# A change to a kernel

A Trainium2 kernel in Tile. Each change is traced through the code before it is run; then its result is given, and at the end why.

## The inputs

From the reference program:

~~~python
D_MODEL = 1024
BATCH = 1
SEQ = 512
DEPTH = 1
DEC_BATCH = 8
DEC_SEQ = 8
PAST_LEN = 4096
PAGE_SIZE = 128
CHUNK = 128
GM_WIDTH = D_MODEL
GM_GROUPS = 8
GM_GROUP_DIM = GM_WIDTH // GM_GROUPS
RET_HEADS = 8
RET_DK = D_MODEL // RET_HEADS
RET_DV = 2 * RET_DK
RET_QK = RET_HEADS * RET_DK
RET_V = RET_HEADS * RET_DV
D_FF = 2816
N_MOD = 9
EPS = 1e-6
ROPE_BASE = 10000.0
IN_SIZES = (GM_WIDTH, GM_WIDTH, RET_QK, RET_QK, RET_V, RET_V, D_MODEL, D_MODEL)
IN_COLS = sum(IN_SIZES)
SPLIT_POINTS = tuple(int(s) for s in np.cumsum(IN_SIZES)[:-1])
kernel_name = "hybrid_gmlp_retention_macaron_adaln_step"
_drawn_inputs = setup_inputs
def setup_inputs(seed: int = 0) -> dict:
    key = jax.random.key(seed)
    ks = jax.random.split(key, 32)
    f32 = jnp.float32
    def nrm(k, shape, scale):
        return jax.random.normal(k, shape, f32) * scale
    def gain(k, shape):
        return 1.0 + 0.02 * jax.random.normal(k, shape, f32)
    return {
        "x_prompt": nrm(ks[0], (BATCH, SEQ, D_MODEL), 1.0),
        "x_sample": nrm(ks[1], (DEC_BATCH, DEC_SEQ, D_MODEL), 1.0),
        "state_ret": nrm(ks[2], (DEPTH, DEC_BATCH, RET_HEADS, RET_DK, RET_DV), 0.5),
        "c_prompt": nrm(ks[3], (BATCH, D_MODEL), 1.0),
        "c_sample": nrm(ks[4], (DEC_BATCH, D_MODEL), 1.0),
        "w_ada": nrm(ks[5], (DEPTH, D_MODEL, N_MOD * D_MODEL), 0.5 * D_MODEL ** -0.5),
        "b_ada": nrm(ks[6], (DEPTH, N_MOD * D_MODEL), 0.01),
        "n1_g": gain(ks[7], (DEPTH, D_MODEL)),
        "w1_gate": nrm(ks[8], (DEPTH, D_MODEL, D_FF), D_MODEL ** -0.5),
        "w1_up": nrm(ks[9], (DEPTH, D_MODEL, D_FF), D_MODEL ** -0.5),
        "w1_down": nrm(ks[10], (DEPTH, D_FF, D_MODEL), D_FF ** -0.5),
        "nm_g": gain(ks[11], (DEPTH, D_MODEL)),
        "w_in": nrm(ks[12], (DEPTH, D_MODEL, IN_COLS), D_MODEL ** -0.5),
        "gm_ln_g": gain(ks[13], (DEPTH, GM_WIDTH)),
        "gm_ln_b": nrm(ks[14], (DEPTH, GM_WIDTH), 0.01),
        "gm_ws": nrm(ks[15], (DEPTH, GM_GROUPS, CHUNK, CHUNK), CHUNK ** -0.5),
        "gm_bs": gain(ks[16], (DEPTH, GM_GROUPS, CHUNK)),
        "w_a": nrm(ks[17], (DEPTH, GM_WIDTH, D_MODEL), GM_WIDTH ** -0.5),
        "w_b": nrm(ks[18], (DEPTH, RET_V, D_MODEL), RET_V ** -0.5),
        "w_o": nrm(ks[19], (DEPTH, D_MODEL, D_MODEL), D_MODEL ** -0.5),
        "n2_g": gain(ks[20], (DEPTH, D_MODEL)),
        "w2_gate": nrm(ks[21], (DEPTH, D_MODEL, D_FF), D_MODEL ** -0.5),
        "w2_up": nrm(ks[22], (DEPTH, D_MODEL, D_FF), D_MODEL ** -0.5),
        "w2_down": nrm(ks[23], (DEPTH, D_FF, D_MODEL), D_FF ** -0.5),
        "final_g": gain(ks[24], (D_MODEL,)),
    }
def setup_inputs(seed=0):
    import zlib
    import numpy as np
    out = dict(_drawn_inputs(seed))
    spreads = {}
    factors = {'n1_g': 8.0,
     'gm_ln_g': 20.668,
     'gm_ln_b': 43.274,
     'gm_bs': 172.276,
     'n2_g': 23.904,
     'final_g': 23.395,
     'w_b': 3.228}
    for name, (base, spread) in spreads.items():
        noise = np.random.default_rng([zlib.crc32(name.encode()), seed]).standard_normal(out[name].shape)
        drawn = base * np.exp(spread * noise) if base else spread * noise
        out[name] = __import__('jax').numpy.asarray(drawn.astype(out[name].dtype))
    for name, factor in factors.items():
        out[name] = (out[name] * factor).astype(out[name].dtype)
    return out
~~~

## The kernel

This version passes the check below. Parts that the changes do not touch are left out, as marked.

~~~python
from contextlib import ExitStack
import concourse.bass as bass
import concourse.tile as tile
from concourse import bass_utils, mybir
from concourse.masks import make_identity
from concourse._compat import with_exitstack
F32 = mybir.dt.float32
F32R = mybir.dt.float32r
AF = mybir.ActivationFunctionType
ALU = mybir.AluOpType
PSUM = bass.MemoryType.PSUM
DRAM = bass.MemoryType.DRAM
P = 128
D = 1024
KC = D // P
NP = 512
NB = 8
LS = 8
NS = NB * LS
T = NP + NS
H = T // 2
FF = 2816
FC = FF // P
HEADS = 8
DV = 256
EPS = 1e-6
NT = 5
# ... lines 28 to 42 stand in the diff
    count = [0]
# ... lines 44 to 65 stand in the diff
    def load_w(src, k0, kc, c0, cols, eng=None):
        return split_w(load_raw(src, k0, kc, c0, cols), eng)
    def split(hi, lo, src):
        ACT.copy(out=hi, in_=src)
        DVE.tensor_tensor(out=lo, in0=src, in1=hi.bitcast(F32), op=ALU.subtract)
    class Chained:
        def __init__(self, eng):
            self.eng, self.on, self.last = eng, False, None
# ... lines 74 to 90 left out
    side = []
    def start(gen, delay=0.0):
        side.append([gen, delay])
        return gen
    def tick(us):
        for s in list(side):
            s[1] -= us
            while s in side and s[1] <= 0:
                try:
                    s[1] += next(s[0])
                except StopIteration:
                    side.remove(s)
    def finish(*gens):
        for s in list(side):
            if not gens or s[0] in gens:
                for _ in s[0]:
                    pass
# ... lines 108 to 114 stand in the diff
    ones = cst.tile([P, P], F32, name="ones")
    POOL.memset(ones, 1.0)
    onesr = cst.tile([P, P], F32R, name="onesr")
    POOL.tensor_copy(out=onesr, in_=ones)
    epsT = cst.tile([P, 1], F32, name="epsT")
    POOL.memset(epsT, EPS)
# ... lines 121 to 129 stand in the diff
    ss = cst.tile([P, 2, NT], F32, name="ss")
    POOL.memset(ss, 1.0)
# ... lines 132 to 138 stand in the diff
    ACT.on = True
    ACT.activation(out=c9, in_=c9, func=AF.Silu)
    psc = bank()
    for k in range(KC):
        PE.transpose(psc[:, k * 9:(k + 1) * 9], in_=c9[:, k, :], identity=ident[0:9, 0:9])
    DVE.tensor_copy(out=cs[:, :, 0:9], in_=psc[:, 0:72].rearrange("p (k c) -> p k c", c=9))
    def ada_mm(ps, k, w):
        g = k % 4
        PE.matmul(
# ... lines 148 to 154 stand in the diff
        for j in range(4):
            PE.transpose(p2[:, j * P:(j + 1) * P], in_=M[:, j * P:(j + 1) * P], identity=ident)
        t = tp.tile([P, 4, 9], F32, tag="m", name=nm("m"), bufs=2)
        DVE.tensor_reduce(
            out=t, in_=p2.rearrange("p (j g x) -> p j x g", j=4, g=4)[:, :, 0:9, :],
            axis=mybir.AxisListType.X, op=ALU.add,
        )
        DVE.tensor_tensor(out=dst, in0=t if len(dst.shape) == 3 else t.rearrange("p (m j) c -> p m j c", m=2),
# ... lines 163 to 181 stand in the diff
        yield pause
# ... lines 183 to 189 stand in the diff
                    :, 0:2, p * 256:(p + 1) * 256],
            )
            ws.append(w)
        yield 0.0
        ps = bank()
        for k in range(KC):
# ... lines 196 to 200 left out
    def ada_rest(strips, pause):
        for s in strips:
            yield from ada_strip(s, pause)
# ... lines 204 to 211 left out
    def scaled(idx, f):
        t = cst.tile([P, KC, 9], F32, name=nm("gate"))
        DVE.tensor_scalar(out=t, in0=mT[:, idx * 8:(idx + 1) * 8, :], scalar1=f, scalar2=None, op0=ALU.mult)
        return t
    def bl(ap):
        return ap.rearrange("p (b l) -> p b l", l=LS)
    def bc(ap):
        return ap.unsqueeze(2).broadcast_to([P, NB, LS])
    class Norm:
        def __init__(self, eng=POOL):
            self.n = [0, 0]
            self.eng = eng
# ... lines 224 to 230 stand in the diff
            else:
                t = half()
                ACT.activation(out=t, in_=x[:, HALF[h]], func=AF.Square)
                (DVE if self.n[h] == KC - 1 else self.eng).tensor_tensor(
                    out=self.acc[h], in0=self.acc[h], in1=t, op=ALU.add
                )
            self.n[h] += 1
        def rstd(self, h):
            ps = bank()
            PE.matmul(ps[:, :H], lhsT=ones, rhs=self.acc[h], start=True, stop=True)
            return rsqrt(ps[:, :H], D, H)
# ... lines 242 to 245 left out
        DVE.scalar_tensor_tensor(out=t, in0=r, scalar=-0.5 / n, in1=r, op0=ALU.mult, op1=ALU.mult)
        DVE.scalar_tensor_tensor(out=t, in0=src, scalar=n * EPS, in1=t, op0=ALU.add, op1=ALU.mult)
        DVE.scalar_tensor_tensor(out=r, in0=t, scalar=1.5, in1=r, op0=ALU.add, op1=ALU.mult)
        return r
    def modulate(xs, c, h, r, g, sh, xa=None):
        w = H if h == 0 else NP - H
        o = h * H
        hh, hl = X[c]
        if xa is None:
            t = half()
            DVE.scalar_tensor_tensor(
                out=t[:, :w], in0=xs[c][:, o:o + w], scalar=g[:, c, 0:1], in1=r[:, :w], op0=ALU.mult, op1=ALU.mult
            )
        else:
            t = xa
            POOL.tensor_tensor(out=t[:, :w], in0=t[:, :w], in1=r[:, :w], op=ALU.mult)
        b = mT[:, sh * 8 + c, 0:1]
        ACT.activation(out=hh[:, o:o + w], in_=t[:, :w], func=AF.Identity, bias=b)
        DVE.scalar_tensor_tensor(
            out=hl[:, o:o + w], in0=t[:, :w], scalar=b, in1=hh[:, o:o + w].bitcast(F32),
            op0=ALU.add, op1=ALU.subtract,
# ... lines 267 to 273 stand in the diff
        for m, op in ((g[:, c0:c1, 1:9], ALU.mult), (mT[:, sh * 8 + c0:sh * 8 + c1, 1:9], ALU.add)):
            DVE.tensor_tensor(out=u4, in0=u4, in1=m.unsqueeze(3).broadcast_to([P, n, NB, LS]), op=op)
        hi, lo = XX[:, 0, c0:c1, NP:T], XX[:, 1, c0:c1, NP:T]
        ACT.copy(out=hi, in_=u)
        DVE.tensor_tensor(out=lo, in0=u, in1=hi.bitcast(F32), op=ALU.subtract)
        if hs is not None:
            ACT.copy(out=hs[:, c0:c1, 0:NS], in_=u)
            ACT.copy(out=hs[:, c0:c1, NS:P], in_=lo.bitcast(F32))
    def resid(x, ps, c, h, g):
        w = H if h == 0 else NP - H
        o = h * H
        DVE.scalar_tensor_tensor(
# ... lines 286 to 292 stand in the diff
        ps = bank() if ps is None else ps
        wh, wl = w
        for k in ks or range(kc):
            xh, xl = X[k]
            for z, (s, m) in enumerate(((wh, xh), (wh, xl), (wl, xh))):
                PE.matmul(
                    ps[:, :H], lhsT=s[:, k, c0:c0 + P], rhs=m[:, HALF[h]],
                    start=k == 0 and z == 0, stop=k == kc - 1 and z == 2,
                )
        return ps
    def block(ws, h, ks=range(KC), banks=None):
        banks = [bank() for _ in ws] if banks is None else banks
        for k in ks:
            for w, ps in zip(ws, banks):
                proj(w, X, h, ks=[k], ps=ps)
            tick(len(ws) * cost(1))
        return banks
    def warm(func):
        t = tp.tile([P, 1], F32, tag="rf", name=nm("warm"), bufs=5)
        ACT.activation(out=t, in_=epsT, func=func)
    def cost(kc):
# ... lines 314 to 319 stand in the diff
        w = H if h == 0 else NP - H
        xa = {}
        ACT.on = True
        for c in range(KC - 2, KC):
            xa[c] = half()
            ACT.activation(
                out=xa[c][:, :w], in_=xs[c][:, h * H:h * H + w], func=AF.Copy, scale=g()[:, c, 0:1]
            )
        for c in range(KC):
            modulate(xs, c, h, r, g(), sh, xa.get(c))
            if h == 1 and c in (0, SG - 1):
                modulate_samples(xs, c and SG, SG if c == 0 else KC, r, g(), sh, hs)
        ACT.on = False
        yield 0.0
    def memo(f):
        kept = []
        def get():
            if not kept:
# ... lines 338 to 401 stand in the diff
            ACT.activation(
                out=XX[0:m, 0, 6 + i, 0:512], in_=xtok[n, i], func=AF.Square, accum_out=ss[0:m, i, n:n + 1]
            )
    psS = bank()
    for c in range(KC):
        ps = bank()
        for n in range(4):
            PE.transpose(
                ps[:, n * P:(n + 1) * P], in_=xtok[n, c // 4][:, (c % 4) * P:(c % 4 + 1) * P], identity=ident
            )
        PE.transpose(
            psS[:, c * NS:(c + 1) * NS], in_=xtok[4, c // 4][:, (c % 4) * P:(c % 4 + 1) * P],
# ... lines 414 to 420 stand in the diff
    DVE.scalar_tensor_tensor(out=t5, in0=r5, scalar=-0.5 / D, in1=r5, op0=ALU.mult, op1=ALU.mult)
# ... lines 422 to 428 stand in the diff
        DVE.tensor_scalar(out=dg[0:m, 0:m], in0=ident[0:m, 0:m], scalar1=r5[0:m, n:n + 1], scalar2=None, op0=ALU.mult)
        if n % 4 == 0:
            ps = bank()
        PE.matmul(ps[:, n % 4 * P:n % 4 * P + m], lhsT=ones[0:m, :], rhs=dg[0:m, 0:m], start=True, stop=True)
        if n >= 3:
            ACT.copy(out=rowr[:, (n // 4) * NP:n * P + m], in_=ps[:, 0:n % 4 * P + m])
    r1 = [rowr[:, HALF[h]] for h in range(2)]
# ... lines 436 to 441 stand in the diff
        c0, c1 = 2 * p, 2 * p + 2
        DVE.scalar_tensor_tensor(
# ... lines 444 to 484 stand in the diff
    def rotary(ps, dst, h):
        t1, t2 = half(), half()
        DVE.tensor_tensor(out=t1, in0=ps[:, :H], in1=rope[:, 0, HALF[h]], op=ALU.mult)
        DVE.tensor_tensor(out=t2[0:64], in0=ps[64:128, :H], in1=rope[64:128, 1, HALF[h]], op=ALU.mult)
        DVE.tensor_tensor(out=t2[64:128], in0=ps[0:64, :H], in1=rope[0:64, 1, HALF[h]], op=ALU.mult)
        POOL.tensor_tensor(out=dst[:, HALF[h]], in0=t1, in1=t2, op=ALU.add)
    lg = [1.0 - 2.0 ** (-5 - i) for i in range(HEADS)]
    def project(hd):
# ... lines 493 to 495 left out
        wg = [load_w(win, 0, KC, RG0 + hd * DV + e * P, P, eng if e == 0 else DVE) for e in range(2)]
        q, k = slot([P, T]), slot([P, T])
        rg = [slot([P, T]) for _ in range(2)]
        ws = (wq, wk, wg[0], wg[1])
        def done(i, h, ps, us=cost(KC)):
            if i < 2:
                rotary(ps, (q, k)[i], h)
            else:
                ACT.activation(out=rg[i - 2][:, HALF[h]], in_=ps[:, :H], func=AF.Silu)
            tick(us)
        if hd == 0:
            for h in range(2):
                for i, ps in enumerate(block(ws[:3], h)):
# ... lines 509 to 516 stand in the diff
            for i in range(4):
                for h in range(2):
                    done(i, h, proj(ws[i], X, h))
        wv = [load_w(win, 4 * i, 4, RV0 + hd * DV, DV) for i in range(2)]
        rv = [slot([P, 2, DV]), slot([P, 2, DV])]
        rt = rts[0]
        rvs = rt.tile([P, DV], F32, tag="rvs", name=nm("rvs"), bufs=2)
        for n in range(4):
            ps = bank()
            i = 0
            for kk in range(KC):
                wh, wl = (w[:, kk % 4, :] for w in wv[kk // 4])
                xh, xl = (x[:, n * P:(n + 1) * P] for x in X[kk])
# ... lines 530 to 534 left out
        ps = bank()
        i = 0
        for kk in range(KC):
# ... lines 538 to 541 left out
        ACT.copy(out=sw[0:NS, :DV], in_=ps[NS:P, :DV])
        ACT.copy(out=sw[NS:P, :DV], in_=ps[0:NS, :DV])
        DVE.tensor_tensor(out=rvs, in0=ps[:, :DV], in1=sw[:, :DV], op=ALU.add)
        tick(16 * 0.109)
        return q, k, rg, rv, rvs
    def core(hd, q, k, rg, rv, rvs, OB):
        rt, selI = rts
# ... lines 549 to 555 left out
        ps = bank()
# ... lines 557 to 564 left out
        ps = bank()
        PE.matmul(ps[0:NS, 0:NS], lhsT=k[:, NP:T], rhs=q[:, NP:T], start=True, stop=True)
        scs = rt.tile([NS, NS], F32, tag="scs", name=nm("scs"), bufs=2)
        DVE.tensor_tensor(out=scs, in0=ps[0:NS, 0:NS], in1=hc[0:NS, P:P + NS], op=ALU.mult)
# ... lines 569 to 578 left out
        ps = bank()
# ... lines 580 to 591 left out
        ps = bank()
# ... lines 593 to 597 left out
        ACT.copy(out=vx, in_=rvs.unsqueeze(1).broadcast_to([P, 2, DV]))
# ... lines 599 to 613 left out
        S = []
# ... lines 615 to 617 left out
            t = rt.tile([P, DV], F32, tag="S", name=nm("S"), bufs=4)
# ... lines 619 to 637 left out
        ACT.copy(out=oi, in_=pi[:, 0:P])
# ... lines 639 to 641 left out
        for e in range(2):
            ps = bank()
            ins = [PE.matmul(ps[:, 0:NS], lhsT=rvs[0:NS, e * P:(e + 1) * P], rhs=scs, start=True, stop=False,
                             skip_group_check=True)]
# ... lines 646 to 666 left out
        DVE.tensor_tensor(out=sq[0], in0=sq[0], in1=sq[1], op=ALU.add)
        sqr = [slot([P, T], F32R) for _ in range(2)]
        split(sqr[0], sqr[1], sq[0])
        for j in range(4):
# ... lines 671 to 675 left out
            s2 = S0[j].rearrange("p b e -> p (b e)")
# ... lines 677 to 681 left out
        for _ in range(2):
# ... lines 683 to 719 left out
    def values(i):
        ws = [load_w(win, 2 * kk, 2, V0 + i * 512, 512) for kk in range(4)]
        for n in range(NT):
            ps = bank()
            for kx in range(KC):
                w = ws[kx // 2]
                if n < 4:
                    xh, xl = (x[:, n * P:(n + 1) * P] for x in X[kx])
# ... lines 728 to 743 left out
            v[n, i] = t
            tick(24 * 0.216)
    values(0)
    values(1)
    finish(prev[0])
# ... lines 749 to 755 stand in the diff
    nc.sync.dma_start(out=wraw, in_=a["gm_wsT"])
    ws8 = gp.tile([NS, 8, LS], F32, name="ws8")
    for b in range(NB):
        nc.sync.dma_start(out=ws8[b * LS:(b + 1) * LS], in_=a["gm_wsT"][0:LS, :, 0:LS])
    bs = gp.tile([P, 8, P], F32, name="bs")
# ... lines 761 to 771 left out
        DVE.bn_aggr(out=mv[0:m, n, :], in_=stats[0:m, n])
    DVE.tensor_scalar(out=var, in0=mv[:, :, 1], scalar1=EPS, scalar2=None, op0=ALU.add)
    I32 = mybir.dt.int32
    DVE.tensor_scalar(out=t5.bitcast(I32), in0=var.bitcast(I32), scalar1=1, scalar2=None, op0=ALU.logical_shift_right)
# ... lines 776 to 778 left out
    for _ in range(4):
        DVE.scalar_tensor_tensor(out=t5, in0=rs, scalar=-0.5, in1=rs, op0=ALU.mult, op1=ALU.mult)
        DVE.tensor_tensor(out=t5, in0=t5, in1=var, op=ALU.mult)
        DVE.scalar_tensor_tensor(out=rs, in0=t5, scalar=1.5, in1=rs, op0=ALU.add, op1=ALU.mult)
    DVE.tensor_tensor(out=wraw, in0=wraw, in1=gmc[:, 0:P].unsqueeze(1).broadcast_to([P, 8, P]), op=ALU.mult)
# ... lines 784 to 808 left out
    def gate_u(g):
        wu = load_w(win, 0, KC, U0 + g * P, P)
# ... lines 811 to 824 left out
    def mix(g):
        gs = slice(g % 4 * P, (g % 4 + 1) * P)
        ps = bank()
# ... lines 828 to 831 left out
        p2 = bank()
# ... lines 833 to 842 left out
        POOL.tensor_tensor(out=t, in0=t, in1=us[g], op=ALU.mult)
# ... lines 844 to 854 left out
        if g + AHEAD < 8:
            gate_u(g + AHEAD)
        else:
            gate_b(g + AHEAD - 7)
    for c in range(4, KC):
# ... lines 860 to 873 stand in the diff
            tick(cost(KC))
    for pr in ([0], [1], [2], [3], [4], [5], [6, 7]):
        W = {c: load_w(a["w_a"][0], 0, KC, c * P, P) for c in pr}
        for h in range(2):
            for c in pr:
                ps = proj(W[c], OA, h)
                t = half()
                DVE.tensor_tensor(out=t, in0=ps[:, :H], in1=sa[c][:, HALF[h]], op=ALU.mult)
# ... lines 882 to 900 stand in the diff
    def tok_part(n, cs):
        m = P if n < 4 else NS
        for c in cs:
            if c % 4 == 0:
                tok[n, c // 4] = bank()
# ... lines 906 to 908 left out
    def tok_end(n):
        m = P if n < 4 else NS
        cl = slice(n * P, n * P + m)
        ps = bank()
        PE.matmul(ps[0:m, 0:2], lhsT=n4.all[:, cl], rhs=ones[:, 0:2], start=True, stop=True)
        r = tp.tile([m, 1], F32, tag="rf", name=nm("rf"), bufs=5)
        t = tp.tile([m, 1], F32, tag="tf", name=nm("tf"), bufs=5)
        ACT.activation(out=r, in_=ps[0:m, 0:1], func=AF.Abs_reciprocal_sqrt, scale=1.0 / D, bias=epsT[0:m])
        DVE.scalar_tensor_tensor(out=t, in0=r, scalar=-0.5 / D, in1=r, op0=ALU.mult, op1=ALU.mult)
# ... lines 918 to 925 stand in the diff
                DVE.tensor_scalar(out=y, in0=tok[n, i][0:m], scalar1=r, scalar2=None, op0=ALU.mult)
            nc.sync.dma_start(out=dst[:, i * 512:(i + 1) * 512], in_=y)
    def early_tokens():
        for n in range(2):
            tok_part(n, range(KC))
            tok_end(n)
            yield 0.0
    def after2(c, h):
# ... lines 934 to 949 stand in the diff
    ("y_sample", (NB, LS, D)),
    ("ret_state_prompt", (1, 1, HEADS, P, DV)),
    ("ret_state_sample", (1, NB, HEADS, P, DV)),
    ("gmlp_v_sample", (1, NB, LS, D)),
]
_PLAIN = ["x_prompt", "x_sample", "state_ret", "w_ada", "w1_gate", "w1_up", "w1_down",
          "w_in", "gm_ln_g", "gm_ln_b", "gm_bs", "w_a", "w_b", "w_o", "w2_gate", "w2_up", "w2_down"]
def shape_constants():
# ... lines 958 to 962 left out
    rope = np.zeros((P, 2, T), f32)
# ... lines 964 to 968 left out
    scale = P ** -0.5
# ... lines 970 to 974 left out
        same = (j[None, :] // LS) == (j[:, None] // LS)
# ... lines 976 to 990 left out
def arrays_of(inputs):
    import numpy as np
    arrays = {n: np.ascontiguousarray(inputs[n]) for n in _PLAIN}
    parts = [np.asarray(inputs[n]).reshape(-1, P) for n in ("b_ada", "n1_g", "nm_g", "n2_g", "final_g")]
# ... lines 995 to 1009 left out
    for name, shape in _OUTS:
# ... lines 1011 to 1015 left out
~~~

## The check

Each version is built for the chip and then run in the instruction-level simulator with its race detector on. The run must end, and the outputs must be finite and agree with the reference within bounds. A version can fail by a data race, a semaphore race, a deadlock, NaN or inf, wrong values, a read of memory that it has not written, or a refusal by the build. The simulator fills memory that was never written with NaN and refuses most reads of bytes that still belong to an earlier tile. Tile gives a tile its slot at its first write; tiles of one tag take their slots in the order in which the code first writes them, while other ready work may be reordered; a deadlock over slots is found when the kernel is built. The race detector takes semaphore waits and drains, with what follows from them, as order. Queue order serves between TensorE's matmuls and transposes, except in the row-tile case below; on another engine it does not order a compute instruction's write after an earlier compute instruction's read, whatever the distance. It also counts as data races, when nothing orders them, two engines on one PSUM bank and 32-partition quadrant, reads included; two matmuls from different row tiles of one tiling mode into one bank and quadrant; and two Pool instructions in which different Q7 cores both read or both write the same 16 partitions, the cores being counted from each operand's start partition. A wait on an engine's compute instruction covers its earlier compute instructions. Most reads of SBUF or PSUM bytes last written under another tensor's name are refused, padding included.

## Change 1, to the kernel above

~~~diff
--- before.py
+++ after.py
@@ -28,15 +28,15 @@
 SG = 3
 WRAW = 5
 WHL = 5
-NSLOT = 30
+NSLOT = 28
+FSLOT = 12
+GROUPS = (5, 6, 5, 6)
 HALF = (slice(0, H), slice(H, T))
 @with_exitstack
 def layer_kernel(ctx: ExitStack, tc: tile.TileContext, a):
     nc = tc.nc
     PE, DVE, POOL = nc.tensor, nc.vector, nc.gpsimd
     cst = ctx.enter_context(tc.tile_pool(name="cst", bufs=1))
-    wp = ctx.enter_context(tc.tile_pool(name="wp", bufs=1))
-    sl = ctx.enter_context(tc.tile_pool(name="sl", bufs=1))
     tp = ctx.enter_context(tc.tile_pool(name="tp", bufs=1))
     pp = ctx.enter_context(tc.tile_pool(name="pp", bufs=8, space=PSUM))
     dr = ctx.enter_context(tc.tile_pool(name="dr", bufs=1, space=DRAM))
@@ -44,22 +44,26 @@
     def nm(s):
         count[0] += 1
         return f"{s}_{count[0]}"
+    now = {}
+    def pool(stack, name, side="left"):
+        return stack.enter_context(tc.tile_pool(name=nm(name), bufs=1, side=side, reuse_waits="tile"))
     def slot(shape, dt=F32):
-        return sl.tile(shape, dt, tag="c", name=nm("c"), bufs=NSLOT)
+        return now["sl"].tile(shape, dt, tag="c", name=nm("c"), bufs=now["slots"])
     def half(dt=F32, w=H):
         return tp.tile([P, w], dt, tag="h", name=nm("h"), bufs=7)
     def bank():
         return pp.tile([P, 512], F32, tag="ps", name=nm("ps"), bufs=8)
     def load_raw(src, k0, kc, c0, cols):
-        raw = wp.tile([P, kc, cols], F32, tag="wraw", name=nm("wraw"), bufs=WRAW)
+        raw = now["raw"].tile([P, kc, cols], F32, tag="wraw", name=nm("wraw"), bufs=now["raws"])
         nc.sync.dma_start(
             out=raw, in_=src[k0 * P:(k0 + kc) * P, c0:c0 + cols].rearrange("(k p) c -> p k c", p=P)
         )
         return raw
+    def high_low(shape):
+        t = now["hl"].tile([P, 2] + shape, F32R, tag="whl", name=nm("whl"), bufs=WHL)
+        return t[:, 0], t[:, 1]
     def split_w(raw, eng=None):
-        kc, cols = raw.shape[1:]
-        hi = wp.tile([P, kc, cols], F32R, tag="whi", name=nm("whi"), bufs=WHL)
-        lo = wp.tile([P, kc, cols], F32R, tag="wlo", name=nm("wlo"), bufs=WHL)
+        hi, lo = high_low(list(raw.shape[1:]))
         ACT.copy(out=hi, in_=raw)
         (eng or DVE).tensor_tensor(out=lo, in0=raw, in1=hi.bitcast(F32), op=ALU.subtract)
         return hi, lo
@@ -108,7 +112,16 @@
                 side.remove(s)
     vec = cst.tile([P, 104], F32, name="vec")
     nc.sync.dma_start(out=vec, in_=a["vec"])
-    c9 = wp.tile([9, KC, P], F32, tag="wraw", name="c9", bufs=WRAW)
+    ffn1 = ExitStack()
+    sreg, xreg, hreg, greg = ExitStack(), ExitStack(), ExitStack(), ExitStack()
+    hs = pool(sreg, "hs", "right").tile([P, KC, P], F32R, name="hs")
+    xp = pool(xreg, "xp", "right")
+    xs = [xp.tile([P, T], F32, name=nm("x1")) for _ in range(KC)]
+    early = pool(hreg, "early", "right")
+    now["raw"] = pool(ffn1, "raw")
+    XS1 = pool(ffn1, "xs1").tile([P, 2, 3, 4, H], F32R, name="xs1")
+    first = pool(greg, "first")
+    c9 = early.tile([9, KC, P], F32, name="c9")
     nc.sync.dma_start(out=c9, in_=a["c"].rearrange("r (k p) -> r k p", p=P))
     ident = cst.tile([P, P], F32, name="ident")
     make_identity(nc, ident)
@@ -121,9 +134,6 @@
     mT = cst.tile([P, 72, 9], F32, name="mT")
     XX = cst.tile([P, 2, KC, T], F32R, name="XX")
     X = [(XX[:, 0, k, :], XX[:, 1, k, :]) for k in range(KC)]
-    qdS = cst.tile([P, 2, 160], F32, name="qdS")
-    POOL.memset(qdS, 0.0)
-    rope = cst.tile([P, 2, T], F32, name="rope")
     cs = cst.tile([P, KC, 32], F32, name="cs")
     POOL.memset(cs, 0.0)
     xtok = {}
@@ -132,7 +142,7 @@
     for i in range(2):
         for n in range(NT):
             rows = P if n < 4 else NS
-            t = slot([rows, 512])
+            t = first.tile([rows, 512], F32, name=nm("xt"))
             src = a["x_prompt"][0, n * P:(n + 1) * P] if n < 4 else a["x_sample"].rearrange("b l d -> (b l) d")
             nc.sync.dma_start(out=t, in_=src[:, i * 512:(i + 1) * 512])
             xtok[n, i] = t
@@ -148,7 +158,7 @@
             ps[32 * g:32 * g + 32], lhsT=cs[:, k, :], rhs=w, start=k < 4, stop=k >= 4, tile_position=(0, 32 * g)
         )
     def ada_end(ps, dst, bias):
-        M = slot([P, 512])
+        M = now["M"]()
         ACT.copy(out=M, in_=ps)
         yield 4.0
         p2 = bank()
@@ -163,19 +173,13 @@
                           in1=bias, op=ALU.add)
     def ada_strip(s, pause=0.0):
         ps = bank()
-        for kk in range(2):
-            ws = []
-            for i in range(2):
-                raw = wp.tile([P, 2, 512], F32, tag="wraw", name=nm("wraw"), bufs=WRAW)
-                k0 = 4 * kk + 2 * i
-                nc.sync.dma_start(
-                    out=raw,
-                    in_=a["w_ada"][0, k0 * P:(k0 + 2) * P, s * 512:(s + 1) * 512].rearrange("(k p) c -> p k c", p=P),
-                )
-                ws.append(raw)
-            for g in range(4):
-                ada_mm(ps, 4 * kk + g, ws[g // 2][:, g % 2, :])
+        for k in range(0, KC, 2):
+            ws = [now["ada"]() for _ in range(2)]
+            for i, w in enumerate(ws):
+                nc.sync.dma_start(out=w, in_=a["w_ada"][0, (k + i) * P:(k + i + 1) * P, s * 512:(s + 1) * 512])
             yield pause
+            for i, w in enumerate(ws):
+                ada_mm(ps, k + i, w)
         yield from ada_end(
             ps, mT[:, 4 * s:4 * s + 4, :], vec[:, 4 * s:4 * s + 4].unsqueeze(2).broadcast_to([P, 4, 9])
         )
@@ -183,7 +187,7 @@
     def ada_first(p):
         ws = []
         for k in range(KC):
-            w = slot([P, 512])
+            w = early.tile([P, 512], F32, tag="w", name=nm("w"), bufs=16)
             nc.sync.dma_start(
                 out=w.rearrange("p (m c) -> p m c", m=2),
                 in_=a["w_ada"][0, k * P:(k + 1) * P, :].rearrange("p (m c) -> p m c", m=9)[
@@ -224,7 +228,7 @@
             self.all = None
         def add(self, x, h):
             if self.all is None:
-                self.all = slot([P, T])
+                self.all = tp.tile([P, T], F32, tag="all", name=nm("all"), bufs=1)
                 self.acc = [self.all[:, HALF[i]] for i in range(2)]
             if self.n[h] == 0:
                 ACT.activation(out=self.acc[h], in_=x[:, HALF[h]], func=AF.Square)
@@ -267,7 +271,7 @@
         )
     def modulate_samples(xs, c0, c1, r, g, sh, hs=None):
         n = c1 - c0
-        u = slot([P, n, NS])
+        u = tp.tile([P, n, NS], F32, tag="u", name=nm("u"), bufs=1)
         for c in range(c0, c1):
             POOL.tensor_tensor(out=u[:, c - c0], in0=xs[c][:, NP:T], in1=r[:, NP - H:H], op=ALU.mult)
         u4 = u.rearrange("p c (b l) -> p c b l", l=LS)
@@ -286,7 +290,7 @@
             out=x[:, o:o + w], in0=ps[:, :w], scalar=g[:, c, 0:1], in1=x[:, o:o + w], op0=ALU.mult, op1=ALU.add
         )
         if h == 1:
-            u = tp.tile([P, NS], F32, tag="s", name=nm("s"), bufs=4)
+            u = tp.tile([P, NS], F32, tag="s", name=nm("s"), bufs=3)
             DVE.tensor_tensor(out=bl(u), in0=bl(ps[:, w:H]), in1=bc(g[:, c, 1:9]), op=ALU.mult)
             POOL.tensor_tensor(out=x[:, NP:T], in0=x[:, NP:T], in1=u, op=ALU.add)
     def proj(w, X, h, kc=KC, c0=0, ks=None, ps=None):
@@ -314,6 +318,7 @@
         return kc * 3 * 0.1225
     LAST = [(0, 0), (0, 1), (1, 0), (1, 1), (2, 0), (2, 1), (3, 0), (3, 1),
             (4, 0), (5, 0), (6, 0), (7, 0), (4, 1), (5, 1), (6, 1), (7, 1)]
+    LAST3 = [(c, h) for c in range(5) for h in range(2)] + [(c, h) for h in range(2) for c in range(5, 8)]
     PLAIN = [(c, h) for c in range(KC) for h in range(2)]
     def norm_gen(norm, xs, h, g, sh, hs=None):
         r = norm.rstd(h)
@@ -338,64 +343,276 @@
                 kept.append(f())
             return kept[0]
         return get
-    def ffn(xs, wg, wu, wd, gate, on_x, early=None):
-        f0 = 0
-        for gi, n in enumerate((8, 6, 8)):
-            G = {}
-            def act(i, h, pg, pu, pay=1):
-                s, g = half(), half()
-                ACT.activation(out=s, in_=pg[:, :H], func=AF.Silu)
-                if pu is None:
-                    tick(pay * cost(KC))
-                    pu = proj(W[i][1], X, h)
-                    pay = 1
-                DVE.tensor_tensor(out=g, in0=pu[:, :H], in1=s, op=ALU.mult)
-                split(G[i][0][:, HALF[h]], G[i][1][:, HALF[h]], g)
-                tick(pay * cost(KC))
-            W = {}
-            if gi == 0:
-                if early:
-                    ws = early[0]
+    XT = XX.rearrange("p z k t -> p z (k t)").rearrange("p z (o j t) -> p z o j t", o=4, j=4)
+    def operands(XS1):
+        ops = {n: (XS1[:, 0, i], XS1[:, 1, i]) for i, n in enumerate(("N11", "B21", "B22"))}
+        ops.update({n: (XT[:, 0, i], XT[:, 1, i]) for i, n in enumerate(("N1", "T2", "N3", "N4"))})
+        return ops
+    def split_x(op, j0, j1, src, neg=False):
+        hi, lo = op[0][:, j0:j1], op[1][:, j0:j1]
+        if neg:
+            ACT.activation(out=hi, in_=src, func=AF.Copy, scale=-1.0)
+            DVE.scalar_tensor_tensor(
+                out=lo, in0=src, scalar=-1.0, in1=hi.bitcast(F32), op0=ALU.mult, op1=ALU.subtract
+            )
+        else:
+            ACT.copy(out=hi, in_=src)
+            DVE.tensor_tensor(out=lo, in0=src, in1=hi.bitcast(F32), op=ALU.subtract)
+    def h_rows(xs, h, r, g, sh, hb, c0, c1):
+        w = H if h == 0 else NP - H
+        o = h * H
+        for c in range(c0, c1):
+            t = half()
+            DVE.scalar_tensor_tensor(
+                out=t[:, :w], in0=xs[c][:, o:o + w], scalar=g[:, c, 0:1], in1=r[:, :w], op0=ALU.mult, op1=ALU.mult
+            )
+            ACT.activation(out=hb[:, c, o:o + w], in_=t[:, :w], func=AF.Identity, bias=mT[:, sh * 8 + c, 0:1])
+    def h_samples(xs, r, g, sh, hb, c0, c1):
+        u = hb[:, c0:c1, NP:T]
+        for c in range(c0, c1):
+            POOL.tensor_tensor(out=hb[:, c, NP:T], in0=xs[c][:, NP:T], in1=r[:, NP - H:H], op=ALU.mult)
+        u4 = u.rearrange("p c (b l) -> p c b l", l=LS)
+        for m, op in ((g[:, c0:c1, 1:9], ALU.mult), (mT[:, sh * 8 + c0:sh * 8 + c1, 1:9], ALU.add)):
+            DVE.tensor_tensor(
+                out=u4, in0=u4, in1=m.unsqueeze(3).broadcast_to([P, c1 - c0, NB, LS]), op=op
+            )
+    def x_combos(ops, hb, hbp, j0, j1, only=None):
+        b11, b12 = hb[:, j0:j1, 0:H], hb[:, j0:j1, H:T]
+        b21, b22 = hb[:, 4 + j0:4 + j1, 0:H], hb[:, 4 + j0:4 + j1, H:T]
+        def combo(name, p, q, op):
+            t = hbp.tile([P, 2, H], F32, tag="tx", name=nm("tx"), bufs=3)[:, 0:j1 - j0]
+            DVE.tensor_tensor(out=t, in0=p, in1=q, op=op)
+            split_x(ops[name], j0, j1, t)
+            return t
+        if only != 1:
+            n1 = combo("N1", b11, b12, ALU.subtract)
+        if only != 0:
+            t2 = hbp.tile([P, 2, H], F32, tag="tx", name=nm("tx"), bufs=3)[:, 0:j1 - j0]
+            DVE.tensor_tensor(out=t2, in0=b22, in1=b12, op=ALU.subtract)
+            DVE.tensor_tensor(out=t2, in0=t2, in1=b11, op=ALU.add)
+            split_x(ops["T2"], j0, j1, t2)
+            split_x(ops["B22"], j0, j1, b22)
+            combo("N3", b12, b22, ALU.subtract)
+            combo("N4", b21, t2, ALU.subtract)
+    def ffn_norm(norm, xs, h, g, sh, hb, hbp, XS1):
+        ops = operands(XS1)
+        r = norm.rstd(h)
+        if h == 0:
+            for c in (0, 2):
+                h_rows(xs, 0, r, g(), sh, hb, c, c + 2)
+                split_x(ops["N11"], c, c + 2, hb[:, c:c + 2, 0:H], True)
+            for c in (4, 6):
+                h_rows(xs, 0, r, g(), sh, hb, c, c + 2)
+                split_x(ops["B21"], c - 4, c - 2, hb[:, c:c + 2, 0:H])
+        else:
+            h_rows(xs, 1, r, g(), sh, hb, 0, 4)
+            h_samples(xs, r, g(), sh, hb, 0, 4)
+            for j in (0, 2):
+                x_combos(ops, hb, hbp, j, j + 2, 0)
+            h_rows(xs, 1, r, g(), sh, hb, 4, 8)
+            h_samples(xs, r, g(), sh, hb, 4, 8)
+            for j in (0, 2):
+                x_combos(ops, hb, hbp, j, j + 2, 1)
+        yield 0.0
+    def prod(ps, w, x, fresh):
+        (wh, wl), (xh, xl) = w, x
+        for j in range(4):
+            for z, (s, m) in enumerate(((wh, xh), (wh, xl), (wl, xh))):
+                PE.matmul(
+                    ps[:, :H], lhsT=s[:, j * P:(j + 1) * P], rhs=m[:, j, :],
+                    start=fresh and j == 0 and z == 0, stop=j == 3 and z == 2, skip_group_check=True,
+                )
+        tick(cost(4))
+    def snap(ps, t=None):
+        if t is None:
+            t = now["raw"].tile([P, H], F32, tag="sn", name=nm("sn"), bufs=3)
+        ACT.copy(out=t, in_=ps[:, :H])
+        return t
+    def raw8(shape):
+        return now["raw"].tile([P] + shape, F32, tag="wraw", name=nm("wraw"), bufs=2)
+    class Pair:
+        def __init__(self, wg, wu, f):
+            self.raw = raw8([2, KC, P])
+            for i, src in enumerate((wg, wu)):
+                nc.sync.dma_start(
+                    out=self.raw[:, i], in_=src[:, f * P:(f + 1) * P].rearrange("(k p) c -> p k c", p=P)
+                )
+            self.q = self.raw.rearrange("p m (z k) c -> p (m z) (k c)", z=2)
+            self.w = {}
+        def put(self, names, src):
+            n = len(names)
+            hl = now["hl"].tile([P, 2, n, 512], F32R, tag="whl", name=nm("whl"), bufs=4)
+            ACT.copy(out=hl[:, 0], in_=src)
+            DVE.tensor_tensor(out=hl[:, 1], in0=src, in1=hl[:, 0].bitcast(F32), op=ALU.subtract)
+            for i, m in enumerate(names):
+                self.w[m] = (hl[:, 0, i], hl[:, 1, i])
+        def split1(self):
+            self.put(("a11", "a12"), self.q[:, 0:2])
+        def split2(self):
+            q = self.q
+            S = self.S = now["raw"].tile([P, 2, 512], F32, tag="sum", name=nm("sum"), bufs=1)
+            DVE.tensor_tensor(
+                out=S, in0=q[:, 2:3].broadcast_to([P, 2, 512]), in1=q[:, 0:4:3], op=ALU.add
+            )
+            self.put(("s3", "s1"), S)
+        def split3(self):
+            q, S = self.q, self.S
+            DVE.tensor_tensor(out=S[:, 0], in0=S[:, 1], in1=q[:, 0], op=ALU.add)
+            DVE.tensor_tensor(out=S[:, 1], in0=S[:, 0], in1=q[:, 1], op=ALU.add)
+            self.put(("s2", "s4"), S)
+        def split4(self):
+            self.put(("a22",), self.q[:, 3:4])
+        def p1(self, ops):
+            self.A = bank()
+            prod(self.A, self.w["a11"], ops["N11"], True)
+            self.s1 = snap(self.A)
+        def p2(self, ops):
+            self.C = bank()
+            prod(self.C, self.w["a12"], ops["B21"], True)
+        def e2(self):
+            self.g = now["sl"].tile([P, T], F32, tag="g", name=nm("g"), bufs=2)
+            g = self.g[:, HALF[0]]
+            DVE.tensor_tensor(out=g, in0=self.C[:, :H], in1=self.s1, op=ALU.subtract)
+            ACT.activation(out=g, in_=g, func=AF.Silu)
+        def p5(self, ops):
+            self.D = bank()
+            prod(self.D, self.w["s1"], ops["N1"], True)
+            self.s5 = snap(self.D)
+        def p6(self, ops, t=None):
+            prod(self.A, self.w["s2"], ops["T2"], False)
+            self.s2 = snap(self.A, t)
+        def p3(self, ops):
+            prod(self.D, self.w["s4"], ops["B22"], False)
+            g = self.g[:, HALF[1]]
+            DVE.tensor_tensor(out=g, in0=self.D[:, :H], in1=self.s2, op=ALU.subtract)
+            ACT.activation(out=g, in_=g, func=AF.Silu)
+        def p7(self, ops):
+            prod(self.A, self.w["s3"], ops["N3"], False)
+            self.t = half()
+            DVE.tensor_tensor(out=self.t, in0=self.A[:, :H], in1=self.s5, op=ALU.subtract)
+        def e7(self):
+            g = self.g[:, HALF[1]]
+            DVE.tensor_tensor(out=g, in0=g, in1=self.t, op=ALU.mult)
+        def p4(self, ops):
+            prod(self.A, self.w["a22"], ops["N4"], False)
+            g = self.g[:, HALF[0]]
+            DVE.tensor_tensor(out=g, in0=self.A[:, :H], in1=g, op=ALU.mult)
+            self.G = slot([P, T], F32R), slot([P, T], F32R)
+            split(self.G[0], self.G[1], self.g)
+    def early_splits(p0, p1):
+        p0.split1()
+        p1.split1()
+        p0.split2()
+        p0.split3()
+    class Down:
+        def __init__(self, wd, f0, n, home):
+            self.wd, self.f0, self.n, self.home = wd, f0, n, home
+            self.raw, self.w = {}, {}
+        def __getitem__(self, c):
+            if c not in self.w:
+                n = self.n
+                if c // 2 not in self.raw:
+                    t = self.raw[c // 2] = raw8([n, 2, P])
+                    nc.sync.dma_start(
+                        out=t, in_=self.wd[self.f0 * P:(self.f0 + n) * P, c // 2 * 256:c // 2 * 256 + 256].rearrange(
+                            "(k p) (c m) -> p k c m", p=P, m=P)
+                    )
+                hl = self.home(c, [P, 2, n, P])
+                src = self.raw[c // 2][:, :, c % 2]
+                ACT.copy(out=hl[:, 0], in_=src)
+                DVE.tensor_tensor(out=hl[:, 1], in0=src, in1=hl[:, 0].bitcast(F32), op=ALU.subtract)
+                self.w[c] = hl[:, 0], hl[:, 1]
+            return self.w[c]
+    def home_wd(c, shape):
+        return now["hl"].tile(shape, F32R, tag="wd", name=nm("wd"), bufs=2)
+    def home_whl(c, shape):
+        return now["hl"].tile(shape, F32R, tag="whl", name=nm("whl"), bufs=4)
+    def ffn(xs, wg, wu, wd, gate, on_x, XS1, greg, first=None, ready=lambda i: None):
+        ops = operands(XS1)
+        ends = [sum(GROUPS[:i + 1]) for i in range(len(GROUPS))]
+        def down(gi, G):
+            n, last = GROUPS[gi], gi == len(GROUPS) - 1
+            f0 = ends[gi] - n
+            if last:
+                warm(AF.Abs_reciprocal_sqrt)
+            W = Down(wd, f0, n, home_whl if last else home_wd)
+            order = LAST if last else PLAIN
+            held = {}
+            if last:
+                for c, h in order[:3]:
+                    held[c, h] = proj(W[c], G, h, kc=n, ks=range(n - 1))
+            for c, h in order:
+                if (c, h) in held:
+                    ps = proj(W[c], G, h, kc=n, ks=[n - 1], ps=held[c, h])
                 else:
-                    ws = [load_w(src, 0, KC, f * P, P, POOL) for f, src in ((0, wg), (0, wu), (1, wg))]
-                W[1] = ws[2], load_w(wu, 0, KC, P, P)
-                for i in range(2):
-                    G[i] = slot([P, T], F32R), slot([P, T], F32R)
-                for h in range(2):
-                    b = early[1][h] if early else block(ws, h)
-                    if early and h == 1:
-                        block(ws, 1, range(6, KC), b)
-                    act(0, h, b[0], b[1], 0)
-                    act(1, h, b[2], None, 0)
-            ACT.on = False
-            for i in range(2 if gi == 0 else 0, n):
-                f = f0 + i
-                W[i] = load_w(wg, 0, KC, f * P, P), load_w(wu, 0, KC, f * P, P)
-                G[i] = slot([P, T], F32R), slot([P, T], F32R)
-                for h in range(2):
-                    act(i, h, proj(W[i][0], X, h), None)
-            if gi == 2:
-                warm(AF.Abs_reciprocal_sqrt)
-            W = {}
-            for c, h in LAST if gi == 2 else PLAIN:
-                if c not in W:
-                    W[c] = load_w(wd, f0, n, c * P, P)
-                ps = proj(W[c], G, h, kc=n)
+                    ps = proj(W[c], G, h, kc=n)
                 resid(xs[c], ps, c, h, gate())
-                if gi == 2:
+                if last:
                     on_x(c, h)
                 tick(cost(n))
-            f0 += n
-    reg = ExitStack()
-    xp = reg.enter_context(tc.tile_pool(name="xp", bufs=1))
-    xs = [xp.tile([P, T], F32, name=nm("x1")) for _ in range(KC)]
+        p = dict(enumerate(first or [Pair(wg, wu, i) for i in range(2)]))
+        if not first:
+            early_splits(p[0], p[1])
+        for i in range(2):
+            p[i].p1(ops)
+        ready(0)
+        for i in range(2):
+            p[i].p2(ops)
+        norms = [s[0] for s in side if s[0].__name__ == "ffn_norm"]
+        if norms:
+            finish(*norms)
+        greg.close()
+        now["sl"], now["slots"] = pool(greg, "slf"), FSLOT
+        ACT.on = False
+        p[1].split2()
+        p[1].split3()
+        for i in range(2):
+            p[i].e2()
+        for i in range(2):
+            p[i].p5(ops)
+        for i in range(2):
+            p[i].p6(ops, half())
+        for i in range(2):
+            p[i].p7(ops)
+        p[0].split4()
+        for i in range(2):
+            p[i].p3(ops)
+            p[i].e7()
+        p[1].split4()
+        G = []
+        todo = [0, 1]
+        for i in range(2, FC + 1):
+            if i < FC:
+                p[i] = Pair(wg, wu, i)
+                p[i].split1()
+                p[i].split2()
+                p[i].split3()
+                p[i].split4()
+                p[i].p1(ops)
+                p[i].p2(ops)
+                p[i].e2()
+            for k in todo:
+                p[k].p4(ops)
+                G.append(p[k].G)
+            todo = [i]
+            if i < FC:
+                p[i].p5(ops)
+                p[i].p6(ops)
+            if i in ends:
+                down(ends.index(i), G)
+                G = []
+            if i < FC:
+                p[i].p3(ops)
+                p[i].p7(ops)
+                p[i].e7()
     parts = [ada_first(p) for p in range(4)]
-    early_w = [(0, a["w1_gate"]), (0, a["w1_up"]), (1, a["w1_gate"])]
-    raws = [load_raw(early_w[0][1][0], 0, KC, 0, P)]
+    now["M"] = lambda: early.tile([P, 512], F32, tag="M", name=nm("M"), bufs=2)
     next(parts[0])
-    raws += [load_raw(src[0], 0, KC, f * P, P) for f, src in early_w[1:]]
-    for p in range(1, 4):
+    pairs = [Pair(a["w1_gate"][0], a["w1_up"][0], 0)]
+    for p in range(1, 3):
         next(parts[p])
+    pairs.append(Pair(a["w1_gate"][0], a["w1_up"][0], 1))
+    next(parts[3])
     for i in range(2):
         for n in range(NT):
             m = P if n < 4 else NS
@@ -414,7 +631,6 @@
             identity=ident[0:NS, 0:NS],
         )
         DVE.tensor_copy(out=xs[c][:, 0:NP], in_=ps)
-    ws = [split_w(raws[0], POOL)]
     s5, r5, t5 = (tp.tile([P, NT], F32, tag=f"n{i}", name=f"n{i}", bufs=1) for i in range(3))
     DVE.tensor_tensor(out=s5, in0=ss[:, 0], in1=ss[:, 1], op=ALU.add)
     ACT.activation(out=r5, in_=s5, func=AF.Abs_reciprocal_sqrt, scale=1.0 / D, bias=epsT)
@@ -422,7 +638,7 @@
     DVE.scalar_tensor_tensor(out=t5, in0=s5, scalar=D * EPS, in1=t5, op0=ALU.add, op1=ALU.mult)
     DVE.scalar_tensor_tensor(out=r5, in0=t5, scalar=1.5, in1=r5, op0=ALU.add, op1=ALU.mult)
     next(parts[0])
-    rowr = slot([P, T])
+    rowr = tp.tile([P, T], F32, tag="all", name="rowr", bufs=1)
     for n in range(NT):
         m = P if n < 4 else NS
         dg = half(w=P)
@@ -436,6 +652,10 @@
     for c in range(KC):
         DVE.tensor_copy(out=xs[c][:, NP:T], in_=psS[:, c * NS:(c + 1) * NS])
     a1 = cst.tile([P, KC, 9], F32, name="a1")
+    greg.close()
+    hb_pool = pool(greg, "hb")
+    hb = hb_pool.tile([P, KC, T], F32, name="hb")
+    ops1 = operands(XS1)
     def first_h(p):
         for _ in parts[p]:
             pass
@@ -444,41 +664,68 @@
             out=a1[:, c0:c1], in0=mT[:, 8 + c0:8 + c1, :], scalar=1.0,
             in1=vec[:, 72 + c0:72 + c1].unsqueeze(2).broadcast_to([P, 2, 9]), op0=ALU.add, op1=ALU.mult,
         )
-        for h in range(2):
-            if h == 1:
-                modulate_samples(xs, c0, c1, r1[1], a1, 0)
-            for c in range(c0, c1):
-                modulate(xs, c, h, r1[h], a1, 0)
-    ws += [split_w(raws[1], DVE), split_w(raws[2], POOL)]
+        h_rows(xs, 0, r1[0], a1, 0, hb, c0, c1)
+        if p < 2:
+            split_x(ops1["N11"], c0, c1, hb[:, c0:c1, 0:H], True)
+        else:
+            split_x(ops1["B21"], c0 - 4, c1 - 4, hb[:, c0:c1, 0:H])
+        h_rows(xs, 1, r1[1], a1, 0, hb, c0, c1)
+        h_samples(xs, r1[1], a1, 0, hb, c0, c1)
+        if p < 2:
+            x_combos(ops1, hb, hb_pool, c0, c1, 0)
+        else:
+            x_combos(ops1, hb, hb_pool, c0 - 4, c1 - 4, 1)
     first_h(0)
-    banks = [None, None]
-    for p in range(4):
-        banks[0] = block(ws, 0, [2 * p], banks[0])
-        if p < 3:
-            next(parts[p + 1])
-        banks[0] = block(ws, 0, [2 * p + 1], banks[0])
-        if p < 3:
-            first_h(p + 1)
-            banks[1] = block(ws, 1, range(2 * p, 2 * p + 2), banks[1])
-    early = ws, banks
-    rest = start(ada_rest(range(4, 18), 5.0), 8.0)
+    next(parts[1])
+    first_h(1)
+    next(parts[2])
+    first_h(2)
+    now["M"] = lambda: hb_pool.tile([P, 2, H], F32, tag="tx", name=nm("tx"), bufs=3).rearrange(
+        "p a b -> p (a b)")[:, 0:512]
+    next(parts[3])
+    hreg.close()
+    now["hl"] = pool(hreg, "hl", "right")
+    early_splits(*pairs)
+    def ready(i):
+        if i == 0:
+            first_h(3)
+    now["ada"] = lambda: now["raw"].tile([P, 512], F32, tag="ada", name=nm("ada"), bufs=2)
     x1d = dr.tile([P, KC, T], F32, name="x1d")
     n2 = Norm()
     a2 = memo(lambda: gain(4, 1))
-    hs = tp.tile([P, KC, P], F32R, tag="hs", name="hs", bufs=1)
     def after1(c, h):
         n2.add(xs[c], h)
         if h == 1:
             nc.sync.dma_start(out=x1d[:, c, :], in_=xs[c])
         if c == 0 and h == 0:
             finish(rest)
-            POOL.memset(rope[:, :, 0:1], 0.0)
-            nc.sync.dma_start(out=rope, in_=a["rope"])
         if c == KC - 1:
             start(norm_gen(n2, xs, h, a2, 3, hs), 5.0 if h == 0 else 9.0)
-    ffn(xs, a["w1_gate"][0], a["w1_up"][0], a["w1_down"][0], memo(lambda: scaled(2, 0.5)), after1, early)
+    now["M"] = now["ada"]
+    first_gate = ada_rest(range(4, 6), 3.0)
+    rest = ada_rest(range(6, 10), 12.0)
+    start(first_gate, 8.0)
+    start(rest, 70.0)
+    def gate1():
+        finish(first_gate)
+        return scaled(2, 0.5)
+    ffn(xs, a["w1_gate"][0], a["w1_up"][0], a["w1_down"][0], memo(gate1), after1, XS1, greg,
+        pairs, ready)
+    greg.close()
+    ffn1.close()
+    hreg.close()
     win = a["w_in"][0]
     U0, V0, Q0, K0, RV0, RG0, GA0, GB0 = 0, 1024, 2048, 3072, 4096, 6144, 8192, 9216
+    tok_pools = ExitStack()
+    now["raw"], now["raws"] = pool(tok_pools, "wp"), WRAW
+    now["hl"] = now["raw"]
+    tk = pool(tok_pools, "tk")
+    now["sl"], now["slots"] = pool(tok_pools, "slt"), NSLOT
+    now["ada"] = now["M"] = lambda: slot([P, 512])
+    qdS = tk.tile([P, 2, 160], F32, name="qdS")
+    POOL.memset(qdS, 0.0)
+    rope = tk.tile([P, 2, T], F32, name="rope")
+    nc.sync.dma_start(out=rope, in_=a["rope"])
     acc = [slot([P, T]) for _ in range(KC)]
     st = ExitStack()
     rts = []
@@ -509,8 +756,9 @@
                     done(i, h, ps, 0)
                 done(3, h, proj(ws[3], X, h))
             finish()
-            reg.close()
-            rts.append(st.enter_context(tc.tile_pool(name="rt", bufs=1)))
+            xreg.close()
+            rts.append(pool(st, "rt", "right"))
+            start(ada_rest(range(10, 18), 20.0), 20.0)
             rts.append(rts[0].tile([P, 2, NS], F32, name="selI"))
             nc.sync.dma_start(out=rts[1], in_=a["selI"])
         else:
@@ -749,7 +997,8 @@
     out_b(HEADS - 1, prev[1])
     st.close()
     st = ExitStack()
-    gp = st.enter_context(tc.tile_pool(name="gp", bufs=1))
+    sreg.close()
+    gp = pool(st, "gp", "right")
     gmc = gp.tile([P, P + NS], F32, name="gmc")
     nc.sync.dma_start(out=gmc, in_=a["gmc"])
     wraw = gp.tile([P, 8, P], F32, name="gws")
@@ -860,14 +1109,15 @@
         gate_b(c)
     st.close()
     st = ExitStack()
-    xp = st.enter_context(tc.tile_pool(name="xp2", bufs=1))
+    xp = pool(st, "xp2", "right")
     xs = [xp.tile([P, T], F32, name=nm("x2")) for _ in range(KC)]
     for c in range(KC):
         nc.sync.dma_start(out=xs[c], in_=x1d[:, c, :])
     sa = []
+    more = pool(tok_pools, "more")
     for c in range(KC):
         w = load_w(win, 0, KC, GA0 + c * P, P)
-        sa.append(slot([P, T]))
+        sa.append(more.tile([P, T], F32, name=nm("sa")) if c >= 6 else slot([P, T]))
         for h in range(2):
             ps = proj(w, X, h)
             ACT.activation(out=sa[c][:, HALF[h]], in_=ps[:, :H], func=AF.Sigmoid)
@@ -882,19 +1132,27 @@
                 DVE.tensor_tensor(out=t, in0=t, in1=acc[c][:, HALF[h]], op=ALU.add)
                 split(X[c][0][:, HALF[h]], X[c][1][:, HALF[h]], t)
                 tick(cost(KC))
+    finish()
+    tok_pools.close()
+    ffn2 = ExitStack()
+    hreg, greg = ExitStack(), ExitStack()
+    now["raw"] = pool(ffn2, "raw")
+    now["hl"] = pool(hreg, "hl", "right")
+    XS1 = pool(ffn2, "xs1").tile([P, 2, 3, 4, H], F32R, name="xs1")
+    hb_pool = pool(greg, "hb")
+    hb = hb_pool.tile([P, KC, T], F32, name="hb")
     n3 = Norm()
     a3 = memo(lambda: gain(7, 2))
     g2 = mT[:, 40:48, :]
-    W = {}
+    Wo = Down(a["w_o"][0], 0, KC, lambda c, shape: (
+        hb_pool.tile(shape, F32R, tag="wo", name=nm("wo"), bufs=1) if c % 3 == 2 else home_wd(c, shape)))
     warm(AF.Abs_reciprocal_sqrt)
-    for c, h in LAST:
-        if c not in W:
-            W[c] = load_w(a["w_o"][0], 0, KC, c * P, P)
-        ps = proj(W[c], X, h)
+    for c, h in LAST3:
+        ps = proj(Wo[c], X, h)
         resid(xs[c], ps, c, h, g2)
         n3.add(xs[c], h)
         if c == KC - 1:
-            start(norm_gen(n3, xs, h, a3, 6), 5.0 if h == 0 else 9.0)
+            start(ffn_norm(n3, xs, h, a3, 6, hb, hb_pool, XS1), 5.0)
         tick(cost(KC))
     n4 = Norm()
     tok = {}
@@ -918,8 +1176,12 @@
         DVE.scalar_tensor_tensor(out=t, in0=ps[0:m, 0:1], scalar=D * EPS, in1=t, op0=ALU.add, op1=ALU.mult)
         DVE.scalar_tensor_tensor(out=r, in0=t, scalar=1.5, in1=r, op0=ALU.add, op1=ALU.mult)
         dst = a["y_prompt"][0, cl] if n < 4 else a["y_sample"].rearrange("b l d -> (b l) d")
+        if n == 2:
+            out = now["raw"].tile([P, 2, 512], F32, tag="sum", name=nm("sum"), bufs=1)
+        else:
+            out = raw8([2, 512])
         for i in range(2):
-            y = slot([m, 512])
+            y = out[0:m, i]
             if i == 0:
                 ACT.activation(out=y, in_=tok[n, i][0:m], func=AF.Copy, scale=r)
             else:
@@ -934,16 +1196,19 @@
         n4.add(xs[c], h)
         ACT.activation(out=xs[c][:, HALF[h]], in_=xs[c][:, HALF[h]], func=AF.Copy, scale=vec[:, 96 + c:97 + c])
         if c == KC - 1 and h == 0:
-            start(early_tokens(), 5.0)
+            start(early_tokens(), 4.0)
         if h == 1 and c in (5, 6):
             for n in range(2, NT):
                 tok_part(n, range(5) if c == 5 else (5,))
-    ffn(xs, a["w2_gate"][0], a["w2_up"][0], a["w2_down"][0], memo(lambda: scaled(8, 0.5)), after2)
+    ffn(xs, a["w2_gate"][0], a["w2_up"][0], a["w2_down"][0], memo(lambda: scaled(8, 0.5)), after2, XS1, greg)
     finish()
     for n in range(2, NT):
         tok_part(n, (6, 7))
     for n in range(2, NT):
         tok_end(n)
+    greg.close()
+    ffn2.close()
+    hreg.close()
     st.close()
 _OUTS = [
     ("y_prompt", (1, NP, D)),
~~~

### Trace

1. The hunks, in order.
- Constants: NSLOT 30 to 28, FSLOT 12, GROUPS (5, 6, 5, 6). Pools `wp` and `sl` leave the kernel-wide stack.
- `now`, `pool(..., side)`, `high_low`: `whi`/`wlo` merge into one tag `whl`.
- Start: right-side pools `hs`, `xp`, `early`; left-side `raw`, `xs1`, `first`. `qdS` and `rope` leave `cst`.
- `ada_strip`: two [P, 512] tiles per step, matmuls after the yield; `M` comes from `now["M"]`.
- Norm `all` and `u` move to `tp`; tag `s` has bufs 3; `LAST3` is added.
- `ffn`: seven block products per pair (`Pair`, `Down`), with operands in XX and XS1.
- Startup: `first_h`, `h_rows`, `x_combos`, `early_splits`.
- Between the FFNs: token pools; strips 10 to 17 run in the token phase; `more` holds `sa[6]` and `sa[7]`.
- Second FFN: `Wo`, `ffn_norm`, token outputs in `raw8` or `sum`.

2. Is the block algebra right? `q` is (gate k0, gate k1, up k0, up k1), called a11, a12, a21, a22. `q[:, 0:4:3]` picks 0 and 3, so s3 = a21+a11 and s1 = a21+a22. Then s2 = s1+a11 and s4 = s2+a12. The data operands are N11 = -B11, N1 = B11-B12, T2 = B22-B12+B11, N3 = B12-B22, N4 = B21-T2.
- Gate h0: C - s1snap = a12·B21 + a11·B11. Right.
- Let U2 = -a11·B11 + s2·T2. This is Winograd's form with a negated gate row. D - s2snap = s1·N1 + s4·B22 - U2. Its B11 terms are s1 + a11 - s2 = 0. Its B12 terms are -s1 + s2 = a11. Its B22 terms are s4 - s2 = a12. Right.
- Up h1: U2 + s3·N3 - s1·N1. B11: -a11+s2-s1 = 0. B12: -s2+s3+s1 = a21. B22: s2-s3 = a22. Right.
- Up h0: U2 + s3·N3 + a22·N4. B11: -a11+s2-a22 = a21. B12: -s2+s3+a22 = 0. B22: s2-s3-a22 = 0. B21: a22. Right.

3. PSUM flags. `prod(self.A, ..., True)` starts bank A. Later products use `start=False` in the same bank and columns, where the bits are set, so they add, as the Trainium skill's PSUM page states. Each `bank()` has one bank, so no other `start` clears its bits. `snap` reads A before p7 in the code, and Tile orders the two.

4. Are the operands written first? In FFN1 `first_h(0)` and `first_h(1)` fill N11 chunks 0 to 3, `first_h(2)` fills B21 0 to 1, and `ready(0)` runs `first_h(3)` between p1 and p2. In FFN2 the h=0 `ffn_norm` starts at (7,0) with delay 5. Ticks of 2.94 follow at (7,0) and (5,1), so it runs before p1. Of the operands it writes XS1 only, while w_o still reads XX. The h=1 generator has 5 - 2.94 = 2.06 left, so it runs within the ticks of 1.47 or at `finish(*norms)`. Its XX writes follow every w_o product. XT covers 8·576 = 4·4·288 columns exactly.

5. Tag `whl`, bufs 4. `early_splits` takes four tiles. p1 and p2 free two, which p[1].split2 and split3 take; p7 frees the two s3/s1 tiles for both split4. At i=2, two a22 tiles plus split1 and split2 fill the tag. split3 waits for p2(2). split4 waits for p4(0), which is later in the code but depends neither on split4 nor on e2(2). Other ready work may pass a waiting write, and `ACT.on` is False, so this resolves. Tag `g`, bufs 2: e2(2) waits for pair 0's split, which needs only p4(0). This resolves too.

6. Other small tags. `sn` (3): s1 twice, both read by e2 before the s5 pair. `sum` (1): S0 ends at p0.split3. `tx` (3): t2, N3, N4. `half` (7): four are held in the first pairs. `c` (12): the largest group has 6 pairs. `LAST` keeps W4 to W7, which is four `whl`. `LAST3` keeps W5 in `wo` and W6, W7 in two `wd`. Banks at the first pairs: A0, A1, C0, C1 plus ada's two; the C banks end at e2, and p5 then takes D0 and D1.

7. cst: 36864+2592+1024+416+1536+96 plus five [P,8,9] tiles of 288 is 43968. tp: 8064+2304+1280+768+288+96+320 = 13120. FFN1 right: 4096+18432+32768+12288 = 67584. FFN1 left: raw 28032, xs1 27648, slf 32256, which is 87936. The sum is 212608. The passing kernel by the same count: 49856+13888+61440+69120+18432 = 212736. The new peak is below it. The token phase with x1: 57088+131840+22528 = 211456; with xp2 and `more`: 57088+131840+18432+4608 = 211968. FFN2 right is again 67584, its left lacks `ada`, and hb with tx and wo adds only 1280 over slf. Everything fits.

8. Pool order. Right stack: hs, xp, early then hl; later hs, rt; then gp, xp2, hl. Left stack: raw, xs1, first/hb/slf; then wp, tk, slt, more; then raw, xs1, hb/slf. Every close takes the top of its side. parts[3]'s `early` weights are read by `next(parts[3])` before `hreg.close()`, and its M sits in `tx`.

9. Modulation data. `ada_rest(range(6, 10))` covers indices 3 and 4 and is finished at (0,0) of the last down. Strips 4 and 5 are finished in `gate1`. Strips 10 to 17 are finished by `finish()` before g2, a3 and the final gate.

10. Does ada in the token phase lock up the `c` slots? Each step takes two slots, and each strip then one M. Eight strips of 5·20+4 take about 830 µs of ticks, while the ticks up to the `sa` loop come to about 500, so strips are probably still live there. If `OA` takes 16 slots, acc 8 and `sa` 0 to 3 fill 28, and `sa[4]` waits for a w_a result. An ada M or first weight queued behind `sa[4]`, whose bank precedes w_a's bank in tag order, would close a cycle. `sa[6]` and `sa[7]` in `more` offset the two lost slots, and `all` and `u` no longer take any. The lines allocating `OA` are left out, so the occupancy is not shown. Otherwise the ada weights are transient, released by `ada_mm`. The question stays open as a risk only.

11. Engine legality. GpSimd touches only SBUF in the new lines. Each DVE operation has at most one PSUM input (`self.A`, `self.C`, `self.D`). Token outputs use `raw8([2, 512])` after the last `Down` raw was split at (7,0), and n=2 takes `sum`, whose last reader is pair 21's split. `rowr` and the norms share tag `all` in disjoint lifetimes.

12. Weighing. The algebra, operand order, tag counts and space all close on printed lines. The riskiest new access is the XX overwrite by `x_combos`, closed by the h=1 generator starting only after the last (7,1) product. The remaining risk is a slot cycle of ada against `sa` in the token phase, possible but not shown. The forecast is a pass, with deadlock the likeliest alternative.

Verdict before the run: it passes the check (chance of passing: 75 in 100).

### Result

The version passed the check. It also gave the right result on a Trainium2 chip.

## Why change 1 passed

A near version deadlocked:

~~~text
DeadlockException: Deadlock detected!
Tile ps_2641_18396 (needed by I-18397, InstMatmult from kernel.py::1166) is waiting for a slot of tag 'ps' of pool 'pp' (bufs=8); all of that tag's slots are held by ps_2633_18365, ps_2634_18370, ps_2635_18372, ps_2636_18377, ps_2637_18379, ps_2638_18384, ps_2639_18386, ps_2640_18391.
If the tiles on a line above must be live at the same time, raise bufs= for their tag or give some of them another tag.
  line 1272, in kernel: with _tile.TileContext(nc) as tc:
~~~

From that version to this one:

~~~diff
--- before.py
+++ after.py
@@ -31,5 +31,5 @@
 NSLOT = 28
 FSLOT = 12
-GROUPS = (4, 6, 6, 6)
+GROUPS = (5, 6, 5, 6)
 HALF = (slice(0, H), slice(H, T))
 @with_exitstack
@@ -703,7 +703,12 @@
             start(norm_gen(n2, xs, h, a2, 3, hs), 5.0 if h == 0 else 9.0)
     now["M"] = now["ada"]
-    rest = ada_rest(range(4, 10), 8.0)
-    start(rest, 30.0)
-    ffn(xs, a["w1_gate"][0], a["w1_up"][0], a["w1_down"][0], memo(lambda: scaled(2, 0.5)), after1, XS1, greg,
+    first_gate = ada_rest(range(4, 6), 3.0)
+    rest = ada_rest(range(6, 10), 12.0)
+    start(first_gate, 8.0)
+    start(rest, 70.0)
+    def gate1():
+        finish(first_gate)
+        return scaled(2, 0.5)
+    ffn(xs, a["w1_gate"][0], a["w1_up"][0], a["w1_down"][0], memo(gate1), after1, XS1, greg,
         pairs, ready)
     greg.close()
@@ -1192,5 +1197,5 @@
         ACT.activation(out=xs[c][:, HALF[h]], in_=xs[c][:, HALF[h]], func=AF.Copy, scale=vec[:, 96 + c:97 + c])
         if c == KC - 1 and h == 0:
-            start(early_tokens(), 5.0)
+            start(early_tokens(), 4.0)
         if h == 1 and c in (5, 6):
             for n in range(2, NT):
~~~

The tight place is the end of the second FFN, where eight `ps` banks serve `tok_part` and `tok_end`. In `LAST`, `after2` at (5,1) runs `tok_part(n, range(5))` for n = 2, 3, 4. Those six banks stay held until their own `tok_end`, after `ffn`. An early token needs `tok[n, 0]`, `tok[n, 1]` and the bank in `tok_end`: three more.

`start(early_tokens(), 4.0)` keeps these apart. The last group has 6 chunks, so `cost(n)` is 6·3·0.1225 = 2.205. After (7,0) 1.795 remains; after (4,1) −0.41, so both tokens run before (5,1) takes its six.

With 5.0, the remainders are 2.795, 0.59 and −1.615. The generator then runs after (5,1)'s `on_x`, and the demand is 6 + 2 + 1 = 9. The near version's message fits: eight holders, `ps_2633` to `ps_2640`, and `ps_2641` waiting in an `InstMatmult`. The id gaps 5, 2, 5, 2, 5, 2 match four transposes then one for each n; the gaps of 5 after `ps_2639` and `ps_2640` match an early token's two full banks. The waiter is `tok_end`'s matmul: that line is 913 in the old kernel and, by the hunk `-918,8 +1176,12`, 1171 in this version; the near version has five lines fewer before it, which gives the message's 1166.

The old kernel kept 5.0, but its last group of 8 ticks 2.94 and ran at (4,1). The rule, bufs=8 for `ps`, comes from the code and the message.

The trace in hindsight. The forecast was right. Steps 2, 4, 5 and 7 carried it; their algebra and 2.94 and 1.47 ticks recount correctly. Step 7's sums add up, but tag `m` is taken as 288, where two tiles of 144 padded to 160 make 320, and its five [P, 8, 9] tiles in `cst` cannot be recounted, since `gain` is left out. Both points weigh equally on the old kernel, so the comparison stands. The place where the near version broke was not examined: step 6 counts banks only "at the first pairs", and step 11 covers the token outputs' SBUF tiles but not their banks.

Step 12 is false in "tag counts and space all close on printed lines": no `ps` count was made for `early_tokens`, where (5,1) holds 6 and a token needs 3, and step 10 left the `c` count open. Step 10 rested on the left-out allocation of `OA`; the pass settles that no `c` slot cycle exists.

To carry over. When a change alters group sizes, and so the `tick` costs, replay each delayed generator against the main order and count the `ps` banks held when it fires, including those kept for later calls.
